# A change to a kernel

A Trainium2 kernel in Tile for eight cores. Each change is traced through the code before it is run; then its result is given, and at the end why.

## The inputs

From the reference program:

~~~python
D_MODEL = 1024
BATCH = 1
SEQ = 512
DEPTH = 1
GDN_HEADS = 8
GDN_HEAD_DIM = 128
GDN_WIDTH = GDN_HEADS * GDN_HEAD_DIM
GDN_CONV = 4
GDN_CHUNK = 64
SC_WIDTH = D_MODEL
SC_CONV = 3
N_EXPERTS = 32
TOP_K = 4
D_FF = D_MODEL
SWIGLU_LIMIT = 7.0
SWIGLU_ALPHA = 1.702
MOE_BLOCK = 128
NORM_EPS = 1e-6
IN_SPLITS = (3 * GDN_WIDTH, GDN_WIDTH, GDN_HEADS, GDN_HEADS, SC_WIDTH, SC_WIDTH, SC_WIDTH, D_MODEL, D_MODEL)
D_IN = 4 * GDN_WIDTH + 2 * GDN_HEADS + 3 * SC_WIDTH + 2 * D_MODEL
kernel_name = 'hybrid_gdn_shortconv_moe_block'
_drawn_inputs = setup_float32
def setup_float32(seed: int = 0) -> dict:
    key = jax.random.key(0)
    ks = jax.random.split(key, 20)
    f32 = jnp.float32
    L = DEPTH
    def nrm(k, shape, fan_in):
        return jax.random.normal(k, shape, f32) * (fan_in ** -0.5)
    def gain(k, shape):
        return 1.0 + 0.02 * jax.random.normal(k, shape, f32)
    def small(k, shape):
        return 0.01 * jax.random.normal(k, shape, f32)
    dt = jnp.exp(jax.random.uniform(ks[6], (L, GDN_HEADS), f32, math.log(1e-3), math.log(1e-1)))
    return {
        'x': jax.random.normal(ks[0], (BATCH, SEQ, D_MODEL), f32),
        'norm_mix_g': gain(ks[1], (L, D_MODEL)),
        'w_in': nrm(ks[2], (L, D_MODEL, D_IN), D_MODEL),
        'gdn_conv_w': nrm(ks[3], (L, GDN_CONV, 3 * GDN_WIDTH), GDN_CONV),
        'gdn_A_log': jnp.log(jax.random.uniform(ks[4], (L, GDN_HEADS), f32, 1.0, 16.0)),
        'gdn_dt_bias': dt + jnp.log(-jnp.expm1(-dt)),
        'gdn_norm_g': gain(ks[5], (L, GDN_HEAD_DIM)),
        'w_o_gdn': nrm(ks[7], (L, GDN_WIDTH, D_MODEL), GDN_WIDTH),
        'sconv_w': nrm(ks[8], (L, SC_CONV, SC_WIDTH), SC_CONV),
        'w_o_sconv': nrm(ks[9], (L, SC_WIDTH, D_MODEL), SC_WIDTH),
        'w_mix_out': nrm(ks[10], (L, D_MODEL, D_MODEL), D_MODEL),
        'norm_ffn_g': gain(ks[11], (L, D_MODEL)),
        'w_router': nrm(ks[12], (L, D_MODEL, N_EXPERTS), D_MODEL),
        'b_router': small(ks[13], (L, N_EXPERTS)),
        'w_gate_up': nrm(ks[14], (L, N_EXPERTS, D_MODEL, 2 * D_FF), D_MODEL),
        'b_gate_up': small(ks[15], (L, N_EXPERTS, 2 * D_FF)),
        'w_down': nrm(ks[16], (L, N_EXPERTS, D_FF, D_MODEL), D_FF),
        'b_down': small(ks[17], (L, N_EXPERTS, D_MODEL)),
        'norm_final_g': gain(ks[18], (D_MODEL,)),
    }
def setup_float32(seed=0):
    import zlib
    import numpy as np
    out = dict(_drawn_inputs(seed))
    spreads = {}
    factors = {'b_gate_up': 8.0, 'b_down': 8.0, 'norm_final_g': 2.911}
    for name, (base, spread) in spreads.items():
        noise = np.random.default_rng([zlib.crc32(name.encode()), seed]).standard_normal(out[name].shape)
        drawn = base * np.exp(spread * noise) if base else spread * noise
        out[name] = __import__('jax').numpy.asarray(drawn.astype(out[name].dtype))
    for name, factor in factors.items():
        out[name] = (out[name] * factor).astype(out[name].dtype)
    return out
def setup_inputs():
    return {k: jnp.asarray(v).astype(jnp.bfloat16) for k, v in setup_float32(0).items()}
~~~

## The kernel

This version passes the check below. Parts that the changes do not touch are left out, as marked.

~~~python
from contextlib import ExitStack
import concourse.bass as bass
import concourse.tile as tile
from concourse import mybir
AX = ("core_a", "core_b", "hbm")
F32 = mybir.dt.float32
F16 = mybir.dt.float16
BF = mybir.dt.bfloat16
I32 = mybir.dt.int32
ALU = mybir.AluOpType
ACTF = mybir.ActivationFunctionType
GROUPS = [list(range(8))]
CAP = 96
N1 = 20
N2 = 8
DEP = mybir.DependencyInfo(mybir.DependencyClass.Sync, mybir.DependencyReason.DATA)
NWARM = 18
NEG = -30000.0
EPS = 1e-6
def input_shard_spec():
    return {
        "gdn_A_log": (None, AX),
        "gdn_dt_bias": (None, AX),
        "sconv_w": (None, None, AX),
        "w_o_gdn": (None, None, AX),
        "w_o_sconv": (None, None, AX),
        "w_gate_up": (None, AX, None, None),
        "b_gate_up": (None, AX, None),
        "w_down": (None, AX, None, None),
    }
def kernel(tc, ins, outs):
    nc = tc.nc
    V, A, P, T, SP = nc.vector, nc.scalar, nc.gpsimd, nc.tensor, nc.sync
    ET = mybir.EngineType
# ... lines 35 to 38 left out
    with ExitStack() as st:
        cst = st.enter_context(tc.sbuf_pool(name="cst", bufs=1))
        per = st.enter_context(tc.sbuf_pool(name="per", bufs=1))
        tmp = st.enter_context(tc.sbuf_pool(name="tmp", bufs=2))
        wch2 = []
        wch1 = st.enter_context(tc.sbuf_pool(name="wch1", bufs=N1))
        g1 = ExitStack()
        wp = g1.enter_context(tc.sbuf_pool(name="wp", bufs=1))
        mx = g1.enter_context(tc.sbuf_pool(name="mx", bufs=1))
        ps = st.enter_context(tc.psum_pool(name="ps", bufs=8))
        def bank(shape, dtype=F32, name="pb"):
            return ps.tile(shape, dtype, tag="bank", name=name)
        sco = per.tile([128, 2, 8, 512], F16, name="sco")
        scall, oall = sco[:, 0], sco[:, 1]
        mrgT = per.tile([128, 8, 64], F16, name="mrgT")
        xpk = per.tile([64, 1024], F16, name="xpk")
        wpk = per.tile([64, 32], F16, name="wpk")
        xall = per.tile([128, 4, 1024], F16, name="xall")
        wall = per.tile([128, 4, 32], F16, name="wall")
        pall = sco[:, 0].bitcast(BF)
        fall = sco[:, 1].bitcast(BF)
        coll = st.enter_context(tc.collective(
            replica_groups=GROUPS, sems=9,
            shared_outs=[sco[:], mrgT[:], xall[:], wall[:]]))
        st.enter_context(tc.manual_schedule(engines={ET.PE, ET.Activation, ET.DVE, ET.SP}))
        def xchg(i, dst, src, **kw):
            inc = coll.remote_dma_broadcast_einops(dst, src, remote_sem=coll.sems[i], **kw)
            coll.wait_inc(coll.sems[i], inc, acquire=[dst])
        rows = cst.tile([32, 128], BF, name="rows")
        rows2 = cst.tile([64, 128], BF, name="rows2")
        warm = tmp.tile([128, 512], BF, name="warm", bufs=1)
# ... lines 70 to 72 left out
        for t in range(4):
            xt = mx.tile([128, 1024], BF, name=f"xin{t}", tag="xr", bufs=4)
            SP.dma_start(out=xt[:], in_=x_d[t * 128:(t + 1) * 128, :])
            xin.append(xt)
        dums = cst.tile([128, 1], F32, name="dums")
        V.memset(dums[:], 0.0)
        dumo = cst.tile([128, 1], F32, name="dumo")
        A.activation(dumo[:], dums[:], ACTF.Softplus)
        al = cst.tile([128, 2], BF, name="al")
        rowg = cst.tile([8, 128], BF, name="rowg")
        SP.dma_start(out=rowg[:], in_=ins["norm_mix_g"][0].rearrange("(k p) -> k p", p=128))
        offs = dict(q=0, k=1024, v=2048, z=3072, xs=4112, gb=5136, gc=6160, gA=7184, gB=8208)
        wb = {}
        def load_w(n):
            wb[n] = wp.tile([128, 8, 128], BF, name=f"w_{n}", tag="wblk", bufs=11)
            SP.dma_start(out=wb[n][:], in_=w_in[:, bass.ds(pid * 128 + offs[n], 128)].rearrange("(k p) c -> p k c", p=128))
        load_w("k")
        wab = wp.tile([128, 8, 2, 8], BF, name="wab")
# ... lines 91 to 101 left out
        xown = per.tile([64, 1024], BF, name="xown")
        SP.dma_start(out=xown[:], in_=x_d[bass.ds(pid * 64, 64), :])
        wr = per.tile([128, 8, 32], BF, name="wr")
        SP.dma_start(out=wr[:], in_=ins["w_router"][0].rearrange("(k p) c -> p k c", p=128))
        brt = per.tile([64, 32], BF, name="brt")
        SP.dma_start(out=brt[:], in_=ins["b_router"][0:1].to_broadcast([64, 32]))
        wog = wp.tile([128, 8, 128], BF, name="wog")
        wos = wp.tile([128, 8, 128], BF, name="wos")
        SP.dma_start(out=wos[:], in_=ins["w_o_sconv"][0].rearrange("(k p) c -> p k c", p=128))
        SP.dma_start(out=wog[:], in_=ins["w_o_gdn"][0].rearrange("(k p) c -> p k c", p=128))
        g3 = per.tile([128, 512], BF, name="g3")
        bdn = per.tile([64, 512], BF, name="bdn")
        chunks, cdma = {}, []
        order = [(0, j) for j in range(8)]
        for e in range(4):
            order += [(e + 1, j) for j in range(8) if e < 3] + [(e, 8 + j) for j in range(4)]
        def load_chunk(pool, i, on=None):
            e, j = order[i]
            if j < 8:
                c = pool.tile([128, 2048], BF, name=f"wgu{e}_{j}", tag="wch")
                d = SP.dma_start(out=c[:], in_=ins["w_gate_up"][0, e, j * 128:(j + 1) * 128, :])
            else:
                c = pool.tile([128, 2, 1024], BF, name=f"wdn{e}_{j}", tag="wch")
                d = SP.dma_start(out=c[:], in_=ins["w_down"][0, e].rearrange("(k p) c -> p k c", p=128)[:, 2 * (j - 8):2 * (j - 8) + 2, :])
            chunks[(e, j)] = c
            cdma.append(d)
            gate(d, cdma[-4] if len(cdma) > 3 else None)
            gate(d, on)
        nload = [0]
        def load(n, on=None):
            for _ in range(n):
                i = nload[0]
                nload[0] += 1
                load_chunk(wch1 if i < N1 or (i - N1) % (N1 + N2) >= N2 else wch2[0], i, on)
        def gate(d, on):
            if on is not None:
                tc.add_manual_dep(d.ins, on.ins.name, DEP)
        def diag(dtype, name, n=128, val=1.0):
            t = cst.tile([n, n], dtype, name=name)
            P.memset(t[:], 0.0)
            P.affine_select(out=t[:], in_=t[:], compare_op=ALU.not_equal, fill=val, base=0,
                            pattern=[[-1, n]], channel_multiplier=1)
            return t
        idf = diag(F32, "idf")
        triu = cst.tile([128, 128], F32, name="triu")
# ... lines 147 to 149 left out
        ioh = cst.tile([128, CAP], F16, name="ioh")
        P.iota(ioh[:], pattern=[[1, CAP]], base=1, channel_multiplier=0, allow_small_or_imprecise_dtypes=True)
        pwc = cst.tile([128, 4, 4], F32, name="pwc")
        for i, v in enumerate([-0.5, -1.0, 0.5, 2.718281828459045]):
            V.memset(pwc[:, i], v)
        onesf = cst.tile([128, 128], F32, name="onesf")
        V.memset(onesf[:], 1.0)
        onesh = cst.tile([128, 128], BF, name="onesh")
        V.memset(onesh[:], 1.0)
        idh = cst.tile([128, 128], F16, name="idh")
        V.tensor_copy(idh[:], idf[:])
        idb = cst.tile([128, 128], BF, name="idb")
        V.tensor_copy(idb[:], idf[:])
        tris = cst.tile([128, 128], BF, name="tris")
        V.tensor_sub(tris[:], triu[:], idf[:])
        id4 = mx.tile([128, 4, 128], F16, name="id4")
        mT4 = mx.tile([128, 4, 128], BF, name="mT4", tag="c5")
        blk4 = mx.tile([128, 4, 128], F16, name="blk4", tag="c7")
        off4 = mx.tile([128, 4, 128], F16, name="off4", tag="c8")
# ... lines 169 to 171 left out
        V.scalar_tensor_tensor(off4[:, 0], in0=tris[:], scalar=-1.0, in1=blk4[:, 0], op0=ALU.mult, op1=ALU.subtract)
        V.tensor_scalar(mT4[:, 0], triu[:], -1.0, -NEG, op0=ALU.add, op1=ALU.mult)
        for t_, s_ in ((id4, idh[:]), (mT4, mT4[:, 0]), (blk4, blk4[:, 0]), (off4, off4[:, 0])):
            for c in range(0 if t_ is id4 else 1, 4):
                P.tensor_copy(t_[:, c], s_)
        wu_p = bank([128, 512], name="wu_p")
        for i in range(NWARM):
            T.matmul(wu_p[:], lhsT=warm[:, 0:128], rhs=warm[:], start=True, stop=True)
        g_p = bank([128, 8], BF, name="g_p")
        T.transpose(g_p[:], rowg[:], idb[:8, :8])
        gcol = cst.tile([128, 8], F32, name="gcol")
        colv = cst.tile([128, 32], F32, name="colv")
        rT_p = []
        def load_colv_pe():
            rT_p.append(bank([128, 32], BF, name="rT_p"))
            T.transpose(rT_p[0][:], rows[:], idb[:32, :32])
        dgs = {}
        def build_dg(eng, n, taps, col0, step):
            t = mx.tile([128, 4, 128], F16, name=f"dg_{n}", tag=dict(k="c2", v="c3", q="c4", s="c13")[n])
            for j in range(taps):
                eng.tensor_scalar(t[:, j], idh[:], colv[:, col0 + step * j:col0 + step * j + 1], None, op0=ALU.mult)
            dgs[n] = t
        def powr(dst, src, which):
            n = src.shape[1]
            P.tensor_tensor(dst, src, pwc[:src.shape[0], which, 0:n], op=ALU.pow)
        ssx = cst.tile([128, 4], F32, name="ssx")
        ssx2 = cst.tile([128, 1], F32, name="ssx2")
        rx = cst.tile([128, 4], F32, name="rx")
        dgx = mx.tile([128, 4, 128], F16, name="dgx", tag="c1")
        junk = mx.tile([128, 1024], BF, name="junk", tag="jA")
        junk2 = mx.tile([128, 1024], BF, name="junk2", tag="jB")
        xT = mx.tile([128, 8, 512], F16, name="xT")
        pv = V.partition_id()
        wabs = cst.tile([128, 8, 2], BF, name="wabs")
        for j in range(2):
            t = 2 * j
            A.activation(junk[:], xin[t][:], ACTF.Square, accum_out=ssx[:, t:t + 1])
            w = 1024 if j == 0 else 512
            V.scalar_tensor_tensor(junk2[:, 0:w], in0=xin[t + 1][:, 0:w], scalar=1.0, in1=xin[t + 1][:, 0:w], op0=ALU.mult, op1=ALU.mult, accum_out=ssx[:, t + 1:t + 2])
            if j == 1:
                A.activation(junk[:, 0:512], xin[3][:, 512:1024], ACTF.Square, accum_out=ssx2[:])
                V.tensor_add(ssx[:, 3:4], ssx[:, 3:4], ssx2[:])
            V.tensor_scalar(ssx[:, t:t + 2], ssx[:, t:t + 2], 1.0 / 1024, EPS, op0=ALU.mult, op1=ALU.add)
            powr(rx[:, t:t + 2], ssx[:, t:t + 2], 0)
        V.tensor_copy(gcol[:], g_p[:])
# ... lines 217 to 219 left out
        def warmup(n):
            wu = bank([128, 512], name="wu_p")
            for _ in range(n):
                T.matmul(wu[:], lhsT=warm[:, 0:128], rhs=warm[:], start=True, stop=True)
        for j in range(2):
            for kb in range(4):
                pt = bank([128, 2, 256], name="xT_p")
                for ki in range(2):
                    k = 2 * kb + ki
                    for ti in range(2):
                        T.matmul(pt[:, ki, ti * 128:(ti + 1) * 128], lhsT=xin[2 * j + ti][:, k * 128:(k + 1) * 128], rhs=dgx[:, 2 * j + ti], start=True, stop=True)
                k = 2 * kb
                A.activation(xT[:, k, j * 256:(j + 1) * 256], pt[:, 0], ACTF.Copy, scale=gcol[:, k:k + 1])
                V.tensor_scalar(xT[:, k + 1, j * 256:(j + 1) * 256], pt[:, 1], gcol[:, k + 1:k + 2], None, op0=ALU.mult)
        alf = cst.tile([128, 2], F32, name="alf")
        V.tensor_copy(alf[:], al[:])
        neA = cst.tile([128, 1], F32, name="neA")
        P.tensor_tensor(neA[:], pwc[:, 3, 0:1], alf[:, 0:1], op=ALU.pow)
        V.tensor_scalar(neA[:], neA[:], -1.0, None, op0=ALU.mult)
        def proj(n):
            p = bank([128, 512], name=f"p_{n}")
            for k in range(8):
                T.matmul(p[:], lhsT=wb[n][:, k], rhs=xT[:, k], start=(k == 0), stop=(k == 7))
            return p
        def conv(n, taps, src):
            p = bank([128, 512], name=f"c_{n}")
            for j in range(taps):
                T.matmul(p[:], lhsT=dgs[n][:, j], rhs=src[:, j:j + 512], start=(j == 0), stop=(j == taps - 1))
            return p
        def t4(name, tag=None, bufs=None):
            return mx.tile([128, 4, 128], F16, name=name, tag=tag or name, bufs=bufs)
        def pads(n, w):
            pr = mx.tile([128, 516], F16, name=f"pr_{n}", tag=f"pr_{n}")
            P.memset(pr[:, 0:w], 0.0)
            return pr
# ... lines 255 to 260 left out
        spl = cst.tile([128, 4], F32, name="spl")
        A.activation(spl[:], ab_p[:, :, 0], ACTF.Softplus, bias=alf[:, 1:2])
        tb = cst.tile([128, 4], F32, name="tb")
        A.activation(tb[:], ab_p[:, :, 1], ACTF.Tanh, scale=0.5)
        load_colv_pe()
        pk = proj("k")
        gg = cst.tile([128, 4], F32, name="gg")
        V.tensor_scalar(gg[:], spl[:], neA[:], None, op0=ALU.mult)
        tgs = mx.tile([128, 4, 128], F32, name="tgs", tag="jB")
# ... lines 270 to 273 left out
        beta = cst.tile([128, 4], F32, name="beta")
        V.tensor_scalar(beta[:], tb[:], 0.5, 0.5, op0=ALU.mult, op1=ALU.add)
        A.activation(prk[:, 3:515], pk[:], ACTF.Copy)
        gc_p = bank([128, 4], name="gc_p")
        T.matmul(gc_p[:], lhsT=triu[:], rhs=gg[:], start=True, stop=True)
        gb_p = bank([128, 4, 128], name="gb_p")
        for c in range(4):
            T.matmul(gb_p[:, c], lhsT=onesf[:], rhs=tgs[:, c], start=True, stop=True)
        ngc = cst.tile([128, 4], F32, name="ngc")
        V.tensor_scalar(ngc[:], gc_p[:], -1.0, None, op0=ALU.mult)
        dT = mx.tile([128, 4, 128], F32, name="dT", tag="jA")
        V.tensor_add(dT[:], gb_p[:], mT4[:])
        ekd = cst.tile([128, 4], F32, name="ekd")
# ... lines 287 to 291 left out
        def silu2(n, cp):
            th = tmp.tile([128, 512], F16, name=f"th_{n}", tag="th", bufs=1)
            A.activation(th[:], cp[:], ACTF.Tanh, scale=0.5)
            s = mx.tile([128, 512], F16, name=f"s_{n}", tag=dict(k="c11", v="c12").get(n, f"s_{n}"))
            V.scalar_tensor_tensor(s[:], in0=th[:], scalar=1.0, in1=cp[:], op0=ALU.add, op1=ALU.mult)
            return s
        DT = t4("DT", "c6")
        egb = mx.tile([128, 4, 128], F16, name="egb")
# ... lines 300 to 303 left out
        P.tensor_tensor(DTa[:], DT[:], blk4[:], op=ALU.mult)
        A.activation(prv[:, 3:515], pvv[:], ACTF.Copy)
        sqk = tmp.tile([128, 512], BF, name="sqk", tag="sq", bufs=1)
        V.tensor_mul(sqk[:], kT[:], kT[:])
        ss_p = bank([128, 8], name="ss_p")
        def ssum(i, s):
            for c in range(4):
                T.matmul(ss_p[:, i * 4 + c:i * 4 + c + 1], lhsT=s[:, c * 128:(c + 1) * 128], rhs=onesh[:, 0:1], start=True, stop=True)
        kk_p = bank([128, 4, 128], name="kk_p")
        for c in range(4):
            cs = slice(c * 128, (c + 1) * 128)
            T.matmul(kk_p[:, c], lhsT=kT[:, cs], rhs=kT[:, cs], start=True, stop=True)
        ssum(0, sqk)
        cv = conv("v", 4, prv)
        ka = cst.tile([128, 4], F32, name="ka")
        V.tensor_scalar(ka[:], ss_p[:, 0:4], 4 * EPS, None, op0=ALU.add)
        rk2 = cst.tile([128, 4], F32, name="rk2")
        V.reciprocal(rk2[:], ka[:])
        vs = cst.tile([128, 4], F32, name="vs")
        powr(vs[:], ka[:], 2)
        V.tensor_mul(rk2[:], rk2[:], beta[:])
        AT = t4("AT0", "c16")
        for c in range(4):
            V.scalar_tensor_tensor(AT[:, c], in0=kk_p[:, c], scalar=rk2[:, c:c + 1], in1=DTa[:, c], op0=ALU.mult, op1=ALU.mult)
        TT = t4("TT0", "TT", 2)
# ... lines 329 to 332 left out
        PT = t4("PT", "c15")
        V.tensor_mul(PT[:], kk_p[:], DTb[:])
        NT = t4("NT", "c14")
        P.tensor_tensor(NT[:], PT[:], off4[:], op=ALU.mult)
        wmix = []
        def load_wmix(k0, k1):
            for k in range(k0, k1):
                w_ = wp.tile([128, 1024], BF, name=f"wmix{k}", tag="wblk", bufs=11)
                d = SP.dma_start(out=w_[:], in_=ins["w_mix_out"][0][k * 128:(k + 1) * 128, :])
                cdma.append(d)
                gate(d, cdma[-4])
                wmix.append(w_)
# ... lines 345 to 348 left out
        def fill(n=1):
            for _ in range(n):
                if fills:
                    fills.pop(0)()
        fv = {}
        def fproj(n, fin):
            def step(i):
                def f():
                    if i == 0:
                        fv["p_" + n] = bank([128, 512], name=f"p_{n}")
                    for k in (2 * i, 2 * i + 1):
                        T.matmul(fv["p_" + n][:], lhsT=wb[n][:, k], rhs=xT[:, k], start=(k == 0), stop=(k == 7))
                    if i == 3:
                        fin(fv["p_" + n])
                return f
            for i in range(4):
                fills.append(step(i))
        def evac_to(n, func=None, scale=1.0):
            def fin(p):
                t = mx.tile([128, 512], F16, name=f"e_{n}", tag=dict(xs="zs", gb="c10").get(n, f"e_{n}"))
                fv[n + "_i"] = A.activation(t[:], p[:], func or ACTF.Copy, scale=scale)
                fv[n] = t
            return fin
        fproj("xs", evac_to("xs"))
        def fin_gc(p):
            V.tensor_mul(prs[:, 2:514], p[:], fv["xs"][:])
        fproj("gc", fin_gc)
        ghalf = cst.tile([128, 1], F32, name="ghalf")
        V.tensor_scalar(ghalf[:], colv[:, 23:24], 0.5, None, op0=ALU.mult)
        def f_xo():
            xo_p = bank([128, 8, 64], BF, name="xo_p")
            for k in range(8):
                T.transpose(xo_p[:, k], xown[:, k * 128:(k + 1) * 128], idb[:64, :64])
            A.activation(xoT[:], xo_p[:], ACTF.Copy)
        xoT = mx.tile([128, 8, 64], F32, name="xoT", tag="jB")
        fproj("gb", evac_to("gb"))
        build_dg(V, "s", 3, 20, 1)
        def f_conv():
            scp = conv("s", 3, prs)
            sc = mx.tile([128, 512], F16, name="sc", tag="sc")
            d = V.tensor_mul(sc[:], scp[:], fv["gb"][:])
            load(1, d)
            xchg(0, scall, sc[:], repeat="R p f -> S p R f")
        fills.append(f_conv)
        def fin_z(p):
            t = mx.tile([128, 512], F16, name="e_z", tag="c9")
            A.activation(t[:], p[:], ACTF.Tanh, scale=0.5)
            zs = mx.tile([128, 512], F16, name="zs", tag="zs")
            V.scalar_tensor_tensor(zs[:], in0=t[:], scalar=1.0, in1=p[:], op0=ALU.add, op1=ALU.mult)
            fv["zs"] = zs
# ... lines 399 to 402 left out
        def tr4(src, name):
            p = bank([128, 4, 128], F16, name=name)
            for c in range(4):
                T.transpose(p[:, c], src[:, c], idh[:])
            return p
        def mm4(lhs, rhs, name):
            p = bank([128, 4, 128], name=name)
            for c in range(4):
                T.matmul(p[:, c], lhsT=lhs[:, c], rhs=rhs[:, c], start=True, stop=True)
            return p
        def addmm(lhs, rhs, add, name):
            p = bank([128, 4, 128], name=name + "p")
            t = t4(name, name[:2], 2 if name[:2] == "TT" else None)
            for c in range(4):
                T.matmul(p[:, c], lhsT=lhs[:, c], rhs=rhs[:, c], start=True, stop=(c < 2))
                if c >= 2:
                    T.matmul(p[:, c], lhsT=idh[:], rhs=add[:, c], start=False, stop=True)
            V.tensor_add(t[:, 0:2], p[:, 0:2], add[:, 0:2])
            A.activation(t[:, 2:4], p[:, 2:4], ACTF.Copy)
            return t
# ... lines 423 to 431 left out
        egc = cst.tile([128, 4], F32, name="egc")
        egl = cst.tile([128, 4], F32, name="egl")
        for lv in range(4):
# ... lines 435 to 441 left out
            if prev is not None:
                TT = addmm(prev, TT, TT, f"TT{lv}")
            prev = a2
            a_, at_ = a2, at2
            if lv == 0:
                A.activation(prq[:, 3:515], pq[:], ACTF.Copy)
                A.activation(egb[:], gb_p[:], ACTF.Exp)
                Nf_p = tr4(NT, "Nf_p")
                fill(2)
            elif lv == 1:
                Nf = t4("Nf", "c5")
                V.tensor_copy(Nf[:], Nf_p[:])
                A.activation(egl[:], gb_p[:, :, 127], ACTF.Exp)
                A.activation(egc[:], ngc[:], ACTF.Exp, scale=-1.0)
                A.activation(ekd[:], ekd[:], ACTF.Exp)
                vt_p = tr4(vT[:].rearrange("p (c i) -> p c i", c=4), "vt_p")
                cq = conv("q", 4, prq)
                qT = silu2("q", cq)
            elif lv == 2:
                R0 = mx.tile([128, 4, 2, 128], F16, name="R0", tag="xr", bufs=4)
                aqT = mx.tile([128, 4, 2, 128], F16, name="aqT", tag="xr", bufs=4)
                V.tensor_scalar(vs[:], vs[:], 0.5, None, op0=ALU.mult)
                V.tensor_mul(ekd[:], ekd[:], rk2[:])
                for c in range(2):
                    A.activation(R0[:, c, 0], vt_p[:, c], ACTF.Copy, scale=vs[:, c:c + 1])
                    A.activation(R0[:, c, 1], kt_p[:, c], ACTF.Copy, scale=egc[:, c:c + 1])
                kq_p = bank([128, 4, 128], name="kq_p")
                for c in range(4):
                    cs = slice(c * 128, (c + 1) * 128)
                    T.matmul(kq_p[:, c], lhsT=kT[:, cs], rhs=qT[:, cs], start=True, stop=True)
                fill(2)
        sqq = tmp.tile([128, 512], BF, name="sqq", tag="sq", bufs=1)
        P.tensor_tensor(sqq[:], qT[:], qT[:], op=ALU.mult)
        for c in range(2, 4):
            A.activation(R0[:, c, 0], vt_p[:, c], ACTF.Copy, scale=vs[:, c:c + 1])
            A.activation(R0[:, c, 1], kt_p[:, c], ACTF.Copy, scale=egc[:, c:c + 1])
        V.tensor_mul(aqT[:, :, 1], kq_p[:], DTb[:])
        fill(2)
        TT = addmm(prev, TT, TT, "TT4")
        ssum(1, sqq)
        rqe = cst.tile([128, 4], F32, name="rqe")
        V.tensor_scalar(rqe[:], ss_p[:, 4:8], 4 * EPS, 128 * EPS, op0=ALU.add, op1=ALU.mult)
        fill(1)
        for c in range(4):
            A.activation(aqT[:, c, 0], kt_p[:, c], ACTF.Copy, scale=ekd[:, c:c + 1])
        Mp = mm4(TT, Nf, "Mp")
        MTp = mm4(Nf, TT, "MTp")
        M, MT = t4("M", "c15"), t4("MT", "c2")
        V.tensor_copy(M[:], Mp[:])
        A.activation(MT[:], MTp[:], ACTF.Copy)
        fill(2)
        def apply(lhs, R, name):
            Rn = mx.tile([128, 4, 2, 128], F16, name=name, tag="xr", bufs=4)
            for hh in range(2):
                p = bank([128, 2, 2, 128], name=f"{name}p{hh}")
                for c in range(2):
                    T.matmul(p[:, c], lhsT=lhs[:, 2 * hh + c], rhs=R[:, 2 * hh + c], start=True, stop=True)
                if hh == 0:
                    V.tensor_copy(Rn[:, 0:2], p[:])
                else:
                    A.activation(Rn[:, 2:4], p[:], ACTF.Copy)
            return Rn
        M2p = mm4(MT, M, "M2p")
        M2 = t4("M2", "c1")
        V.tensor_copy(M2[:, 0:2], M2p[:, 0:2])
        A.activation(M2[:, 2:4], M2p[:, 2:4], ACTF.Copy)
        IMT = t4("IMT", "c3")
        V.tensor_add(IMT[:], MT[:], id4[:])
        R1 = apply(TT, R0, "R1")
        fill(1)
        GT = addmm(M2, IMT, IMT, "GT")
        fill(2)
        UW = apply(GT, R1, "UW")
# ... lines 515 to 518 left out
        S = [None]
        def s_evac(c, sp):
            s = mx.tile([128, 128], F16, name=f"S{c + 1}")
            A.activation(s[:], sp[:], ACTF.Copy)
            S.append(s)
        load_wmix(5, 8)
        load(1)
        for j in range(2):
            f_ = slice(512 * j, 512 * j + 512)
            SP.dma_start(out=g3[64 * j:64 * j + 64], in_=ins["norm_final_g"].rearrange("(o d) -> o d", o=1)[:, f_].to_broadcast([64, 512]))
            SP.dma_start(out=bdn[32 * j:32 * j + 32], in_=ins["b_down"][0][:, f_])
        s0 = bank([128, 128], name="S_p0")
        T.matmul(s0[:], lhsT=aqT[:, 0, 0], rhs=UW[:, 0, 0], start=True, stop=True)
        s_evac(0, s0)
        trp = bank([128, 2, 2, 128], name="trp")
        for c in (1, 2):
            T.matmul(trp[:, c - 1], lhsT=UW[:, c, 1], rhs=aqT[:, c], start=True, stop=True)
        trq = bank([128, 128], name="trq")
        T.matmul(trq[:], lhsT=UW[:, 3, 1], rhs=aqT[:, 3, 1], start=True, stop=True)
        for c in (1, 2):
            V.scalar_tensor_tensor(AcT[:, c], in0=idh[:], scalar=egl[:, c:c + 1], in1=trp[:, c - 1, 0], op0=ALU.mult, op1=ALU.subtract)
# ... lines 540 to 543 left out
        sso = cst.tile([128, 4], F32, name="sso")
        ro = cst.tile([128, 4], F32, name="ro")
        dgo = t4("dgo", "c8")
        oT = mx.tile([128, 512], F16, name="oT", tag="c14")
        def o_mm(c):
            d = o_p[c // 2][:, c % 2]
            T.matmul(d, lhsT=aqT[:, c, 1], rhs=UW[:, c, 0], start=True, stop=(c == 0))
            if c > 0:
                T.matmul(d, lhsT=QeT[:, c], rhs=S[c][:], start=False, stop=True)
        def o_stat(c):
            jo = tmp.tile([128, 128], F32, name="jo", tag="jo")
            d = o_p[c // 2][:, c % 2]
            A.activation(jo[:], d, ACTF.Square, accum_out=sso[:, c:c + 1])
            V.tensor_copy(oraw[:, c], d)
        def o_pow(j):
            s_ = slice(2 * j, 2 * j + 2)
            V.scalar_tensor_tensor(sso[:, s_], in0=sso[:, s_], scalar=1.0 / 128, in1=rqe[:, s_], op0=ALU.mult, op1=ALU.add)
            powr(ro[:, s_], sso[:, s_], 0)
        def o_dg(j):
            for c in (2 * j, 2 * j + 1):
                V.tensor_scalar(dgo[:, c], idh[:], ro[:, c:c + 1], None, op0=ALU.mult)
        def o_out(j):
            oT_p = bank([128, 2, 128], name="oT_p")
            for c in range(2):
                T.matmul(oT_p[:, c], lhsT=oraw[:, 2 * j + c], rhs=dgo[:, 2 * j + c], start=True, stop=True)
            f_ = slice(256 * j, 256 * j + 256)
            d = V.scalar_tensor_tensor(oT[:, f_], in0=oT_p[:].rearrange("p c i -> p (c i)"), scalar=ghalf[:], in1=fv["zs"][:, f_], op0=ALU.mult, op1=ALU.mult)
            xchg(1 + j, oall[:, :, f_], oT[:, f_], repeat="R p f -> S p R f")
            if j == 1:
                load(3, d)
        def s_step(c):
            sp = bank([128, 128], name=f"S_p{c}")
            T.matmul(sp[:], lhsT=aqT[:, c, 0], rhs=UW[:, c, 0], start=True, stop=False)
            T.matmul(sp[:], lhsT=AcT[:, c], rhs=S[c][:], start=False, stop=True)
            s_evac(c, sp)
        o_mm(0)
        fill(1)
# ... lines 581 to 599 left out
        wrf = mx.tile([128, 8, 32], F32, name="wrf", tag="c9")
        V.tensor_copy(wrf[:], wr[:])
        def pos8(m):
            return 2 * (m % 4) + m // 4
        g2c = mx.tile([128, 8, 64], F16, name="g2c", tag="c13")
        for k in range(8):
            V.tensor_scalar(g2c[:, pos8(k)], onesh[:, 0:64], colv[:, 24 + k:25 + k], None, op0=ALU.mult)
        fill(99)
        rT2_p = bank([128, 64], BF, name="rT2_p")
        T.transpose(rT2_p[:], rows2[:], idb[:64, :64])
        bcol = cst.tile([128, 64], F32, name="bcol")
        V.tensor_copy(bcol[:], rT2_p[:])
# ... lines 612 to 614 left out
        mB = mx.tile([128, 512], F32, name="mB", tag="xr", bufs=4)
        V.scalar_tensor_tensor(mB[:], in0=fv["gB"][:], scalar=1.0, in1=yb_p[:], op0=ALU.add, op1=ALU.mult)
        mA = mx.tile([128, 512], F32, name="mA", tag="xr", bufs=4)
        mrg = mx.tile([128, 512], F16, name="mrg", tag="c10")
        for j in range(2):
            f_ = slice(256 * j, 256 * j + 256)
            ya_p = bank([128, 256], name="ya_p")
            for k in range(8):
                T.matmul(ya_p[:], lhsT=wog[:, k], rhs=oall[:, k, f_], start=(k == 0), stop=(k == 7))
            V.scalar_tensor_tensor(mA[:, f_], in0=fv["gA"][:, f_], scalar=1.0, in1=ya_p[:], op0=ALU.add, op1=ALU.mult)
            d = V.tensor_add(mrg[:, f_], mA[:, f_], mB[:, f_])
        xchg(3, mrgT[:], mrg[:].rearrange("p (s f) -> p s f", s=8), rearrange="R p S f -> S p R f")
        load(4, d)
# ... lines 628 to 631 left out
        hT = per.tile([128, 4, 2, 64], F32, name="hT")
        for a in range(2):
            V.scalar_tensor_tensor(hT[:, :, a], in0=hp[:, 4 * a:4 * a + 4], scalar=0.5, in1=xoT[:, 4 * a:4 * a + 4], op0=ALU.mult, op1=ALU.add)
        sqh = mx.tile([128, 8, 64], F16, name="sqh", tag="c11")
        A.activation(sqh[:], hT[:].rearrange("p k a t -> p (k a) t"), ACTF.Square)
        hg = mx.tile([128, 8, 64], F32, name="hg", tag="jA")
        hgh = mx.tile([128, 8, 64], F16, name="hgh", tag="c12")
        V.tensor_mul(hgh[:], hT[:].rearrange("p k a t -> p (k a) t"), g2c[:])
        ssh_p = bank([64, 1], name="ssh_p")
        for k in range(8):
            T.matmul(ssh_p[:], lhsT=sqh[:, k], rhs=onesh[:, 0:1], start=(k == 0), stop=(k == 7))
        xps = []
        for n in range(2):
            xp = bank([64, 4, 128], F16, name=f"xp{n}")
            for k in range(4):
                T.transpose(xp[:, k], hgh[:, pos8(4 * n + k)], idh[:])
            xps.append(xp)
        ssh = cst.tile([64, 1], F32, name="ssh")
        V.tensor_scalar(ssh[:], ssh_p[:], 1.0 / 1024, EPS, op0=ALU.mult, op1=ALU.add)
        r2 = cst.tile([64, 1], F32, name="r2")
        powr(r2[:], ssh[:], 0)
        V.tensor_mul(hg[:], hT[:].rearrange("p k a t -> p (k a) t"), g2c[:])
        for n in range(2):
            dst = xpk[:, n * 512:(n + 1) * 512].rearrange("p (k d) -> p k d", k=4)
            if n == 0:
                V.tensor_scalar(dst, xps[n][:], r2[:], None, op0=ALU.mult)
            else:
                A.activation(dst, xps[n][:], ACTF.Copy, scale=r2[:])
        xchg(4, xall[:], xpk[:], repeat="R (q p) f -> S (R p) q f", sizes=dict(q=4, p=16))
        lg_p = bank([64, 32], name="lg_p")
        for k in range(8):
            T.matmul(lg_p[:], lhsT=hg[:, pos8(k)], rhs=wrf[:, k], start=(k == 0), stop=(k == 7))
        lg = cst.tile([64, 32], F32, name="lg")
        V.scalar_tensor_tensor(lg[:], in0=lg_p[:], scalar=r2[:], in1=brt[:], op0=ALU.mult, op1=ALU.add)
        m8 = cst.tile([64, 8], F32, name="m8")
        V.max(m8[:], lg[:])
        nm = cst.tile([64, 1], F32, name="nm")
        V.tensor_scalar(nm[:], m8[:, 0:1], -1.0, None, op0=ALU.mult)
        ex = cst.tile([64, 32], F32, name="ex")
        A.activation(ex[:], lg[:], ACTF.Exp, bias=nm[:])
        m4 = cst.tile([64, 8], F32, name="m4")
        V.memset(m4[:], 3.0e38)
        V.tensor_copy(m4[:, 0:4], m8[:, 0:4])
        mr = cst.tile([64, 32], F32, name="mr")
        V.match_replace(mr[:], m4[:], lg[:], -3.0e38)
        msk = cst.tile([64, 32], F32, name="msk")
        V.tensor_tensor(msk[:], mr[:], lg[:], op=ALU.not_equal)
        em = cst.tile([64, 32], F32, name="em")
        sm = cst.tile([64, 1], F32, name="sm")
        V.scalar_tensor_tensor(em[:], in0=msk[:], scalar=1.0, in1=ex[:], op0=ALU.mult, op1=ALU.mult, accum_out=sm[:])
        rs = cst.tile([64, 1], F32, name="rs")
        V.reciprocal(rs[:], sm[:])
        d = V.tensor_scalar(wpk[:], em[:], rs[:], None, op0=ALU.mult)
        wpk2 = cst.tile([64, 64], F16, name="wpk2")
        wT = cst.tile([64, 2, 64], F16, name="wT")
        V.memset(wT[:], 0.0)
        xchg(5, wall[:], wpk[:], repeat="R (q p) f -> S (R p) q f", sizes=dict(q=4, p=16))
        for j in range(2):
            V.tensor_copy(wpk2[:, 32 * j:32 * j + 32], wpk[:])
# ... lines 691 to 693 left out
        T.transpose(wT_p[:], wpk2[:], idh[:64, :64])
        A.activation(wT[0:32, 0], wT_p[0:32], ACTF.Copy)
        A.activation(wT[32:64, 1], wT_p[32:64], ACTF.Copy)
        g1.close()
        mx = st.enter_context(tc.sbuf_pool(name="mx2", bufs=1, reuse_waits="tile"))
        wch2.append(st.enter_context(tc.sbuf_pool(name="wch2", bufs=N2, reuse_waits="tile")))
        part = mx.tile([128, 4, 1024], BF, name="part")
        fin = mx.tile([128, 512], BF, name="fin")
        jh = mx.tile([128, 512], BF, name="jh")
        h = mx.tile([128, 512], F32, name="h")
        pair = mx.tile([128, 128], F32, name="pair")
        wl = cst.tile([128, 4, 4], F32, name="wl")
        V.tensor_copy(wl[:], wall[:, :, bass.ds(pv * 4, 4)])
        load(48 - nload[0])
        mk = cst.tile([128, 16], BF, name="mk")
        V.tensor_scalar(mk[:], wl[:].rearrange("p q e -> p (q e)"), 0.0, None, op0=ALU.is_gt)
        rk_p = bank([128, 16], name="rk_p")
        T.matmul(rk_p[:], lhsT=tris[:], rhs=mk[:], start=True, stop=False)
        for d in range(1, 4):
            T.matmul(rk_p[:, 4 * d:16], lhsT=onesh[:], rhs=mk[:, 0:16 - 4 * d], start=False, stop=(d == 3))
        pos = cst.tile([128, 16], F32, name="pos")
        V.scalar_tensor_tensor(pos[:], in0=rk_p[:], scalar=1.0, in1=mk[:], op0=ALU.add, op1=ALU.mult)
        sel = mx.tile([128, 4, 4, CAP], F16, name="sel")
        for q in range(4):
            V.tensor_tensor(sel[:, q], ioh[:].unsqueeze(1).to_broadcast([128, 4, CAP]), pos[:, q * 4:q * 4 + 4].unsqueeze(2).to_broadcast([128, 4, CAP]), op=ALU.is_equal)
        xg = mx.tile([128, 8, 4, CAP], F16, name="xg")
        for kg in range(2):
            xp_ = [bank([128, 4, CAP], name="xg_p") for _ in range(4)]
            for q in range(4):
                for k in range(4):
                    T.matmul(xp_[k][:], lhsT=xall[:, q, (4 * kg + k) * 128:(4 * kg + k + 1) * 128], rhs=sel[:, q], start=(q == 0), stop=(q == 3))
            for k in range(4):
                if k % 2 == 0:
                    A.activation(xg[:, 4 * kg + k], xp_[k][:], ACTF.Copy)
                else:
                    V.tensor_copy(xg[:, 4 * kg + k], xp_[k][:])
        swT = mx.tile([CAP, 4, 4, 128], BF, name="swT")
        sws = {}
        def build_sw(e):
            for q in range(4):
                sw = tmp.tile([128, CAP], BF, name="sw", tag="sw", bufs=4)
                V.tensor_scalar(sw[:], ioh[:], pos[:, q * 4 + e:q * 4 + e + 1], wl[:, q, e:e + 1], op0=ALU.is_equal, op1=ALU.mult)
                sws[e, q] = sw
        def build_swT(e):
            sp = bank([CAP, 4, 128], BF, name="swT_p")
            for q in range(4):
                T.transpose(sp[:, q], sws[e, q][:], idb[:])
            A.activation(swT[:, e], sp[:], ACTF.Copy)
        yv = mx.tile([CAP, 4, 1024], BF, name="yv")
        hid = {}
        def gate_up(e, hf):
            if hf == 0:
                hid[e] = mx.tile([128, 8, CAP], F16, name="hid", tag="hid", bufs=2)
            gp = bank([128, 4, CAP], name="gp")
            up = bank([128, 4, CAP], name="up")
            for (dst, base) in ((gp, 0), (up, 1024)):
                for m in range(4):
                    c0 = base + (hf * 4 + m) * 128
                    for k in range(8):
                        T.matmul(dst[:, m], lhsT=chunks[(e, k)][:, c0:c0 + 128], rhs=xg[:, k, e], start=(k == 0), stop=(k == 7))
            ga = mx.tile([128, 4, CAP], F16, name="ga", tag="ga", bufs=2)
            ua = mx.tile([128, 4, CAP], F16, name="ua", tag="ua", bufs=2)
            for m in range(4):
                b0 = e * 16 + hf * 4 + m
                V.tensor_scalar(ga[:, m], gp[:, m], bcol[:, b0:b0 + 1], 7.0, op0=ALU.add, op1=ALU.min)
            ht = mx.tile([128, 4, CAP], F16, name="ht", tag="ht", bufs=2)
            A.activation(ht[:], ga[:], ACTF.Tanh, scale=0.851)
            for m in range(4):
                b0 = e * 16 + hf * 4 + m
                V.tensor_scalar(ua[:, m], up[:, m], bcol[:, b0 + 8:b0 + 9], 7.0, op0=ALU.add, op1=ALU.min)
            V.tensor_scalar(ua[:], ua[:], -7.0, 1.0, op0=ALU.max, op1=ALU.add)
            V.tensor_mul(ga[:], ga[:], ua[:])
            V.scalar_tensor_tensor(hid[e][:, hf * 4:hf * 4 + 4], in0=ht[:], scalar=1.0, in1=ga[:], op0=ALU.add, op1=ALU.mult)
        def down(e):
            for n in range(2):
                yp = bank([CAP, 512], name="yp")
                for k in range(8):
                    T.matmul(yp[:], lhsT=hid[e][:, k], rhs=chunks[(e, 8 + k // 2)][:, k % 2, n * 512:(n + 1) * 512], start=(k == 0), stop=(k == 7))
                A.activation(yv[:, e, n * 512:(n + 1) * 512], yp[:], ACTF.Copy, scale=0.5)
        def residual():
            hp2 = bank([128, 512], name="hp2")
            for k in range(4):
                T.matmul(hp2[:, k * 128:(k + 1) * 128], lhsT=hT[:, k].rearrange("p a t -> p (a t)"), rhs=idf[:], start=True, stop=True)
            A.activation(h[:], hp2[:], ACTF.Copy)
            bp = bank([128, 512], name="bp")
            T.matmul(bp[:], lhsT=wT[:].rearrange("p a t -> p (a t)"), rhs=bdn[:], start=True, stop=True)
            V.tensor_add(h[:], h[:], bp[:])
        def combine(n, es, add):
            f_ = slice(512 * n, 512 * n + 512)
            for q in range(4):
                cp = bank([128, 512], name="cp")
                pe_add = add and q % 2 == 1
                for e in es:
                    T.matmul(cp[:], lhsT=swT[:, e, q], rhs=yv[:, e, f_], start=(e == es[0]), stop=(e == es[-1] and not pe_add))
                if pe_add:
                    T.matmul(cp[:], lhsT=idb[:], rhs=part[:, q, f_], start=False, stop=True)
                if q % 2 == 1:
                    A.activation(part[:, q, f_], cp[:], ACTF.Copy)
                elif add:
                    V.tensor_add(part[:, q, f_], cp[:], part[:, q, f_])
                else:
                    V.tensor_copy(part[:, q, f_], cp[:])
        V.memset(pair[:], 0.0)
        for a in range(2):
            for b in range(2):
                V.tensor_copy(pair[64 * a:64 * a + 64, 64 * b:64 * b + 64], idf[64 * a:64 * a + 64, 64 * a:64 * a + 64])
        gate_up(0, 0)
        build_sw(0)
        gate_up(0, 1)
        build_swT(0)
        gate_up(1, 0)
        down(0)
        residual()
        build_sw(1)
        gate_up(1, 1)
        build_swT(1)
        gate_up(2, 0)
        down(1)
        build_sw(2)
        gate_up(2, 1)
        build_swT(2)
        gate_up(3, 0)
        down(2)
        build_sw(3)
        gate_up(3, 1)
        build_swT(3)
        for n in range(2):
            combine(n, [0, 1, 2], False)
        down(3)
        for n in range(2):
            combine(n, [3], True)
            xchg(6 + n, pall[64 * n:64 * n + 64], part[:, :, 512 * n:512 * n + 512], rearrange="R (S p) q f -> S (q p) R f", sizes=dict(p=16))
        fp = bank([128, 512], name="fp")
        T.matmul(fp[:], lhsT=idf[:], rhs=h[:], start=True, stop=False)
        warmup(4)
        for r in range(8):
            T.matmul(fp[:], lhsT=idb[:], rhs=pall[:, r], start=False, stop=(r == 7))
        ssf = cst.tile([128, 1], F32, name="ssf")
        A.activation(jh[:], fp[:], ACTF.Square, accum_out=ssf[:])
        ssf_p = bank([128, 1], name="ssf_p")
        T.matmul(ssf_p[:], lhsT=pair[:], rhs=ssf[:], start=True, stop=True)
        V.tensor_scalar(ssf[:], ssf_p[:], 1.0 / 1024, EPS, op0=ALU.mult, op1=ALU.add)
        r3 = cst.tile([128, 1], F32, name="r3")
        powr(r3[:], ssf[:], 0)
# ... lines 838 to 840 left out
        for a in range(2):
            (SP if a == 0 else A).dma_start(out=ov[a], in_=fall[64 * a:64 * a + 64])
~~~

## The check

Each version is built for the chip and then run in the instruction-level simulator with its race detector on. The run must end, and the outputs must be finite and agree with the reference within bounds. A version can fail by a data race, a semaphore race, a deadlock, NaN or inf, wrong values, a read of memory that it has not written, or a refusal by the build. The simulator fills memory that was never written with NaN and refuses most reads of bytes that still belong to an earlier tile. Tile gives a tile its slot at its first write; tiles of one tag take their slots in the order in which the code first writes them, while other ready work may be reordered; a deadlock over slots is found when the kernel is built.

## Change 1, to the kernel above

~~~diff
--- before.py
+++ after.py
@@ -115,13 +115,13 @@
         order = [(0, j) for j in range(8)]
         for e in range(4):
             order += [(e + 1, j) for j in range(8) if e < 3] + [(e, 8 + j) for j in range(4)]
-        def load_chunk(pool, i, on=None):
+        def load_chunk(pool, i, on=None, c=None):
             e, j = order[i]
             if j < 8:
-                c = pool.tile([128, 2048], BF, name=f"wgu{e}_{j}", tag="wch")
+                c = pool.tile([128, 2048], BF, name=f"wgu{e}_{j}", tag="wch") if c is None else c
                 d = SP.dma_start(out=c[:], in_=ins["w_gate_up"][0, e, j * 128:(j + 1) * 128, :])
             else:
-                c = pool.tile([128, 2, 1024], BF, name=f"wdn{e}_{j}", tag="wch")
+                c = pool.tile([128, 2, 1024], BF, name=f"wdn{e}_{j}", tag="wch") if c is None else c
                 d = SP.dma_start(out=c[:], in_=ins["w_down"][0, e].rearrange("(k p) c -> p k c", p=128)[:, 2 * (j - 8):2 * (j - 8) + 2, :])
             chunks[(e, j)] = c
             cdma.append(d)
@@ -711,6 +711,9 @@
         T.matmul(rk_p[:], lhsT=tris[:], rhs=mk[:], start=True, stop=False)
         for d in range(1, 4):
             T.matmul(rk_p[:, 4 * d:16], lhsT=onesh[:], rhs=mk[:, 0:16 - 4 * d], start=False, stop=(d == 3))
+        ct_p = bank([128, 4], name="ct_p")
+        for q in range(4):
+            T.matmul(ct_p[:], lhsT=onesh[:], rhs=mk[:, 4 * q:4 * q + 4], start=(q == 0), stop=(q == 3))
         pos = cst.tile([128, 16], F32, name="pos")
         V.scalar_tensor_tensor(pos[:], in0=rk_p[:], scalar=1.0, in1=mk[:], op0=ALU.add, op1=ALU.mult)
         sel = mx.tile([128, 4, 4, CAP], F16, name="sel")
@@ -727,6 +730,10 @@
                     A.activation(xg[:, 4 * kg + k], xp_[k][:], ACTF.Copy)
                 else:
                     V.tensor_copy(xg[:, 4 * kg + k], xp_[k][:])
+        cnt = mx.tile([128, 4], I32, name="cnt")
+        V.tensor_copy(cnt[:], ct_p[:])
+        cmax = mx.tile([128, 1], I32, name="cmax")
+        V.tensor_reduce(cmax[:], ct_p[:], axis=mybir.AxisListType.X, op=ALU.max)
         swT = mx.tile([CAP, 4, 4, 128], BF, name="swT")
         sws = {}
         def build_sw(e):
@@ -741,16 +748,18 @@
             A.activation(swT[:, e], sp[:], ACTF.Copy)
         yv = mx.tile([CAP, 4, 1024], BF, name="yv")
         hid = {}
-        def gate_up(e, hf):
+        def gate_up(e, hf, xs_=None):
+            first = xs_ is None
+            xs_ = xg[:, :, e] if first else xs_
             if hf == 0:
-                hid[e] = mx.tile([128, 8, CAP], F16, name="hid", tag="hid", bufs=2)
+                hid[e] = mx.tile([128, 8, CAP], F16, name="hid", tag="hid" if first else "hid2", bufs=2 if first else 1)
             gp = bank([128, 4, CAP], name="gp")
             up = bank([128, 4, CAP], name="up")
             for (dst, base) in ((gp, 0), (up, 1024)):
                 for m in range(4):
                     c0 = base + (hf * 4 + m) * 128
                     for k in range(8):
-                        T.matmul(dst[:, m], lhsT=chunks[(e, k)][:, c0:c0 + 128], rhs=xg[:, k, e], start=(k == 0), stop=(k == 7))
+                        T.matmul(dst[:, m], lhsT=chunks[(e, k)][:, c0:c0 + 128], rhs=xs_[:, k], start=(k == 0), stop=(k == 7))
             ga = mx.tile([128, 4, CAP], F16, name="ga", tag="ga", bufs=2)
             ua = mx.tile([128, 4, CAP], F16, name="ua", tag="ua", bufs=2)
             for m in range(4):
@@ -764,12 +773,13 @@
             V.tensor_scalar(ua[:], ua[:], -7.0, 1.0, op0=ALU.max, op1=ALU.add)
             V.tensor_mul(ga[:], ga[:], ua[:])
             V.scalar_tensor_tensor(hid[e][:, hf * 4:hf * 4 + 4], in0=ht[:], scalar=1.0, in1=ga[:], op0=ALU.add, op1=ALU.mult)
-        def down(e):
+        def down(e, dst=None):
+            dst = yv[:, e] if dst is None else dst
             for n in range(2):
                 yp = bank([CAP, 512], name="yp")
                 for k in range(8):
                     T.matmul(yp[:], lhsT=hid[e][:, k], rhs=chunks[(e, 8 + k // 2)][:, k % 2, n * 512:(n + 1) * 512], start=(k == 0), stop=(k == 7))
-                A.activation(yv[:, e, n * 512:(n + 1) * 512], yp[:], ACTF.Copy, scale=0.5)
+                A.activation(dst[:, n * 512:(n + 1) * 512], yp[:], ACTF.Copy, scale=0.5)
         def residual():
             hp2 = bank([128, 512], name="hp2")
             for k in range(4):
@@ -793,6 +803,34 @@
                     V.tensor_add(part[:, q, f_], cp[:], part[:, q, f_])
                 else:
                     V.tensor_copy(part[:, q, f_], cp[:])
+        def extra(e, p):
+            posp = mx.tile([128, 4], F32, name="posp")
+            V.tensor_scalar(posp[:], pos[:].rearrange("p (q e) -> p e q", e=4)[:, e], -float(p * CAP), None, op0=ALU.add)
+            sel2 = mx.tile([128, 4, CAP], F16, name="sel2")
+            sp = bank([CAP, 4, 128], BF, name="swT_p")
+            for q in range(4):
+                V.tensor_scalar(sel2[:, q], ioh[:], posp[:, q:q + 1], None, op0=ALU.is_equal)
+                sw = tmp.tile([128, CAP], BF, name="sw", tag="sw", bufs=4)
+                V.tensor_scalar(sw[:], sel2[:, q], wl[:, q, e:e + 1], None, op0=ALU.mult)
+                T.transpose(sp[:, q], sw[:], idb[:])
+            swT2 = mx.tile([CAP, 4, 128], BF, name="swT2")
+            A.activation(swT2[:], sp[:], ACTF.Copy)
+            xg2 = mx.tile([128, 8, CAP], F16, name="xg2")
+            for k in range(8):
+                xp = bank([128, CAP], name="xg_p")
+                for q in range(4):
+                    T.matmul(xp[:], lhsT=xall[:, q, k * 128:(k + 1) * 128], rhs=sel2[:, q], start=(q == 0), stop=(q == 3))
+                V.tensor_copy(xg2[:, k], xp[:])
+            for hf in range(2):
+                gate_up(e, hf, xg2)
+            yv2 = mx.tile([CAP, 1024], BF, name="yv2")
+            down(e, yv2)
+            for n in range(2):
+                f_ = slice(512 * n, 512 * n + 512)
+                for q in range(4):
+                    cp = bank([128, 512], name="cp")
+                    T.matmul(cp[:], lhsT=swT2[:, q], rhs=yv2[:, f_], start=True, stop=True)
+                    V.tensor_add(part[:, q, f_], cp[:], part[:, q, f_])
         V.memset(pair[:], 0.0)
         for a in range(2):
             for b in range(2):
@@ -819,6 +857,19 @@
         build_swT(3)
         for n in range(2):
             combine(n, [0, 1, 2], False)
+        hold = dict(chunks), dict(hid)
+        with tc.If(nc.values_load(cmax[0:1, 0:1], min_val=0, max_val=512) > CAP):
+            fc = [wch1.tile([128, 2048] if j < 8 else [128, 2, 1024], BF, name=f"fc{j}", tag="wch") for j in range(12)]
+            for e in range(4):
+                ce = nc.values_load(cnt[0:1, e:e + 1], min_val=0, max_val=512)
+                with tc.If(ce > CAP):
+                    for j in range(12):
+                        load_chunk(None, order.index((e, j)), c=fc[j])
+                    for p in range(1, -(-512 // CAP)):
+                        with tc.If(ce > p * CAP):
+                            extra(e, p)
+        for d, h_ in zip((chunks, hid), hold):
+            d.update(h_)
         down(3)
         for n in range(2):
             combine(n, [3], True)
~~~

### Trace

1. The hunks in order.
 - `load_chunk` gains `c=None`: a given tile replaces `pool.tile`, and the DMA, `chunks[...]`, `cdma` and `gate` lines stay.
 - `ct_p`, a [128,4] F32 tile of tag "bank", with four matmuls.
 - `cnt` [128,4] and `cmax` [128,1], both I32 in the second `mx`, read from `ct_p` by DVE after the `xg` copies.
 - `gate_up` gains `xs_`, and tag "hid2" (1 buffer) when it is given.
 - `down` gains `dst`.
 - `extra(e, p)`: `posp`, `sel2`, `swT2`, `xg2`, `yv2`, tags "sw", "bank", "hid2", and adds into `part`.
 - Before `down(3)`: two levels of count test around 12 tiles `fc` of tag "wch", then `chunks` and `hid` restored.

2. Unchanged path. With `c=None` the conditional expression still calls `pool.tile`. In `gate_up`, `xg[:, :, e]` indexed by `[:, k]` is the old `xg[:, k, e]`, 96 columns. In `down`, `yv[:, e]` indexed by `[:, n*512:...]` is the old destination. `hid` keeps its tag and two buffers. The ordinary calls are identical.

3. The counts. `mk` is flattened as `p (q e)`, so `mk[:, 4 * q:4 * q + 4]` holds four experts for one q. Trip q=0 has start=True, q=1 and 2 have neither flag, q=3 stops. A 128×128 matrix of ones sums over partitions, so every row of `ct_p` holds counts up to 512, exact in fp32. The start clears the bits of its own bank only, and no other group has that bank while `ct_p` lives. DVE reads PSUM legally as fp32 and writes I32 to SBUF. The reduction is a maximum along the free dimension, so nothing is accumulated at low precision.

4. Does holding `ct_p` across the gather deadlock the eight banks? After it come four `xg_p` tiles for kg=0 and four for kg=1, while the readers of `ct_p` stand behind the kg=1 DVE copies. With strict rotation the eighth tile would take the bank of `ct_p`, whose release waits on that very tile. Strict rotation is ruled out by the printed code: `ss_p` is first written at `ssum(0, sqk)` and read again after `TT4`, with far more than eight banks first written between, and that kernel builds. Slots therefore come from whichever are free. At kg=1, `ct_p` plus four kg=0 banks are held, three are free, and the fourth follows the ACT copy of kg=0, k=0, which depends on nothing later. No cycle.

5. The 12 `fc` tiles. Pool choice: i=0..19 goes to `wch1`, 20..27 to `wch2`, 28..47 to `wch1`. By `order`, 28..31 is (1,8..11), 32..39 is (3,0..7), 40..43 is (2,8..11), 44..47 is (3,8..11). Could `fc` displace weights that `down(3)` still needs? Tiles 28..43 have their last reads in `down(1)`, `gate_up(3, 1)` and `down(2)`, all written above the test. That frees 16 of 20 slots, and 12 are wanted. The four slots of (3,8..11) stay owned. `fc[j]` shapes are [128,2048] for j<8 and [128,2,1024] above, matching the two DMA branches.

6. Does `down(3)` find the right tiles afterwards? While the code is traced, `load_chunk` sets `chunks[(3, j)]` to `fc[j]`, and `gate_up(3, 0, xg2)` replaces `hid[3]`. Both dictionaries were copied into `hold` before, and `d.update(h_)` puts every key back before `down(3)`. The original `hid[3]` is in tag "hid", which `extra` does not use, so its slot is not taken.

7. `extra` by hand, p=1: `posp = pos - 96`, so positions 97..192 match `ioh` values 1..96; p=5 covers 481..576, past 512. `range(1, 6)` is complete. `pos` viewed as `p e q` and taken at e gives four elements at step 4, legal. `sw` is [128,96] BF, and its transpose gives 96 partitions by 128 in BF, matching `sp`. Four `sw` tiles fit four buffers. `xg2` is written for all k before `gate_up` reads it. Both halves of `hid2` are written before `down`. `yv2` is written in two halves before the combine. `part` was fully written by `combine(n, [0, 1, 2], False)`, so the add reads defined bytes. ACT wrote its odd q and DVE adds to them; the tile's access history orders these.

8. Space, per partition in bytes. `wch1` 81920; `per` 34688; `cst` as printed about 6240 with 32-byte padding; `tmp` 4864; `wch2` 32768; second `mx` before the change 41984. Sum 202464. New: `cnt`, `cmax`, `posp` 96; `sel2` 768; `swT2` 1024; `xg2` 1536; `hid2` 1536; `yv2` 2048: 7008. Total 209472. The Trainium skill's SBUF page leaves about 208 KiB usable, so about 3,400 remain. Left-out lines may hold small `cst` tiles, but nothing printed needs that much more.

9. Conditional parts. `cmax[0:1, 0:1]` and `cnt[0:1, e:e + 1]` are written by DVE before the test is traced, and the load is an ordinary tile read. All four expert bodies write the same `fc` tiles, so tile dependencies already run between sibling blocks; the `gate(d, cdma[-4])` edge from the first load of e=1 to a load of e=0 is of that kind. Could a skipped sibling leave its waiter hanging? If Tile treats a block as one unit, the wait attaches to the unit; the printed lines do not contradict it, though this is the least proven place. No exchange is inside a block, so cores that take different branches still meet the same remote increments.

10. Are the blocks entered? The mean load is 512·4/32 = 64, and the earlier version passes with a capacity of 96, so the added work is probably skipped. Either way its arithmetic extends the same sum.

11. Weighing. No certain fault appears. The riskiest new access is the slot reuse by `fc` beside the live `(3, 8..11)`, closed by the index rule that leaves 16 of 20 slots free and by the `hold` restore. Residual doubts are the roughly 3.4 KB of margin and dependencies between sibling conditional blocks. Forecast: it passes.

Verdict before the run: it passes the check (chance of passing: 66 in 100).

### Result

The version passed the check.

## Why change 1 passed

A near version deadlocked:

~~~text
concourse.bass_interp.DeadlockException: Deadlock detected!
Tile wgu0_0_2170 (needed by I-2154, BassTileConditionalBlock from kernel.py::861) is waiting for a slot of tag 'wch' of pool 'wch1' (bufs=20); only 4 of that tag's slots are held (by wdn3_10_1240, wdn3_11_1242, wdn3_8_1236, wdn3_9_1238), but this control-flow block can't start until as many are free as its body uses.
If the tiles on a line above must be live at the same time, raise bufs= for their tag or give some of them another tag.
Core 0, ins I-7912, InstMatmult from kernel.py::781 deadlocked waiting for instruction I-2154, BassTileConditionalBlock from kernel.py::861 to start in instruction I-7912
[cut]
~~~

From that version to this one:

~~~diff
--- before.py
+++ after.py
@@ -116,11 +116,11 @@
         for e in range(4):
             order += [(e + 1, j) for j in range(8) if e < 3] + [(e, 8 + j) for j in range(4)]
-        def load_chunk(pool, i, on=None):
+        def load_chunk(pool, i, on=None, c=None):
             e, j = order[i]
             if j < 8:
-                c = pool.tile([128, 2048], BF, name=f"wgu{e}_{j}", tag="wch")
+                c = pool.tile([128, 2048], BF, name=f"wgu{e}_{j}", tag="wch") if c is None else c
                 d = SP.dma_start(out=c[:], in_=ins["w_gate_up"][0, e, j * 128:(j + 1) * 128, :])
             else:
-                c = pool.tile([128, 2, 1024], BF, name=f"wdn{e}_{j}", tag="wch")
+                c = pool.tile([128, 2, 1024], BF, name=f"wdn{e}_{j}", tag="wch") if c is None else c
                 d = SP.dma_start(out=c[:], in_=ins["w_down"][0, e].rearrange("(k p) c -> p k c", p=128)[:, 2 * (j - 8):2 * (j - 8) + 2, :])
             chunks[(e, j)] = c
@@ -860,9 +860,10 @@
         hold = dict(chunks), dict(hid)
         with tc.If(nc.values_load(cmax[0:1, 0:1], min_val=0, max_val=512) > CAP):
+            fc = [wch1.tile([128, 2048] if j < 8 else [128, 2, 1024], BF, name=f"fc{j}", tag="wch") for j in range(12)]
             for e in range(4):
                 ce = nc.values_load(cnt[0:1, e:e + 1], min_val=0, max_val=512)
                 with tc.If(ce > CAP):
                     for j in range(12):
-                        load_chunk(wch1, order.index((e, j)))
+                        load_chunk(None, order.index((e, j)), c=fc[j])
                     for p in range(1, -(-512 // CAP)):
                         with tc.If(ce > p * CAP):
~~~

The place that could most easily have broken is the slot demand of the outer `tc.If` on tag 'wch' of pool 'wch1' (bufs=20). The near run states the deciding rule in its message: "this control-flow block can't start until as many are free as its body uses".

There, `load_chunk(wch1, order.index((e, j)))` requested twelve new tiles in each of four expert bodies, 48 by trace of the loops. Only wdn3_8 to wdn3_11 were held, so 16 slots were free. The message does not print the body's count, but twelve would have fitted, so more than 16 were demanded. The four held tiles are last read by `down(3)`, written after the block. The stuck InstMatmult waits for I-2154 to start; counted from the hunk headers, its line 781 is the yp matmul in `down`, and the call that reads the held tiles is `down(3)`. I-2154 waits for slots that only that reader frees, which closes a cycle.

In the passing version, `fc = [... for j in range(12)]` is taken once and every expert loads into it through `c=fc[j]`, so `c is None` is false and no further tile of tag 'wch' is requested. Twelve is at most 16, so the block starts before `down(3)`. `hold` and `d.update(h_)` restore `chunks[(3, 8)]` to `chunks[(3, 11)]` for that reader.

On a chip. No chip run of this version is shown, and a pass in the simulator leaves that open.

The trace in hindsight. One description is wrong, without effect on the verdict: step 1 speaks of two levels of count test around `fc`, but `fc` stands inside the outer test alone, and below it come `ce > CAP` and `ce > p * CAP`, three levels in all. Step 5 decided it: of 20 slots, indices 28..43 are last read in `down(1)`, `gate_up(3, 1)` and `down(2)`, leaving 16 for "12 are wanted"; only (3,8..11) stay owned. The recount agrees. It asked about displaced weights, not about a block that must find all its slots at the start, but the same count closes both.

Step 8 recounts to 209472 with about 3,400 spare, though its `cst` figure leaves out unprinted lines; the build settles the fit. Step 9 rested on a guess about a block as one unit; the near message confirms that for slots, and the pass settles the sibling blocks for the build, and in the simulator only for the branches that were taken. Step 10's "probably skipped" is a guess; whether a core entered the blocks is not shown by the result.

To carry over. When loads move into a Tile conditional block while tiles that are read after it, but not in it, hold slots of a tag, count the tiles that its whole body requests on that tag, and compare with the slots that are left.
